# A change to a kernel

A Trainium2 kernel in raw Bass for eight cores. Each change is traced through the code before it is run; then its result is given, and at the end why.

## The inputs

From the reference program:

~~~python
D_MODEL = 1024
BATCH = 4
SEQ = 4096
DEPTH = 1
MEM_LEN = 256
POOL_WINDOWS = (2, 4, 8, 16)
POOL_GROUPS = 4
POOL_GROUP_DIM = D_MODEL // 8
POOL_WIDTH = POOL_GROUPS * POOL_GROUP_DIM
RET_HEADS = 4
RET_QK_DIM = D_MODEL // 8
RET_V_DIM = D_MODEL // 4
RET_QK_WIDTH = RET_HEADS * RET_QK_DIM
RET_V_WIDTH = RET_HEADS * RET_V_DIM
RET_CHUNK = 128
ROPE_BASE = 10000.0
XA_HEADS = 4
XA_HEAD_DIM = D_MODEL // 8
XA_WIDTH = XA_HEADS * XA_HEAD_DIM
N_BRANCHES = 3
IN_WIDTHS = (POOL_WIDTH, RET_QK_WIDTH, RET_QK_WIDTH, RET_V_WIDTH, RET_V_WIDTH, XA_WIDTH, N_BRANCHES * D_MODEL)
N_GROUPS = 4
EXPERTS_PER_GROUP = 8
TOP_K = 2
D_EXPERT = D_MODEL // 4
LN_EPS = 1e-5
ALPHA = (2.0 * DEPTH) ** 0.25
BETA = (8.0 * DEPTH) ** -0.25
kernel_name = 'hybrid_pool_retention_memory_hmoe'
~~~

The reference program's inputs, by name, type and shape, before any split over the cores:

~~~text
x: float32 [4, 4096, 1024]
mem: float32 [4, 256, 1024]
positions: int32 [4, 4096]
w_in: float32 [1, 1024, 7168]
w_pool_grp: float32 [1, 4, 128, 128]
pool_scale: float32 [1, 512]
ret_gn_w: float32 [1, 4, 256]
w_mem_kv: float32 [1, 1024, 1024]
w_br_pool: float32 [1, 512, 1024]
w_br_ret: float32 [1, 1024, 1024]
w_br_xa: float32 [1, 512, 1024]
w_out: float32 [1, 1024, 1024]
ln1_w: float32 [1, 1024]
ln1_b: float32 [1, 1024]
w_grp_router: float32 [1, 1024, 4]
b_grp_router: float32 [1, 4]
w_exp_router: float32 [1, 1024, 32]
b_exp_router: float32 [1, 32]
w_exp_gate: float32 [1, 4, 8, 1024, 256]
w_exp_up: float32 [1, 4, 8, 1024, 256]
w_exp_down: float32 [1, 4, 8, 256, 1024]
ln2_w: float32 [1, 1024]
ln2_b: float32 [1, 1024]
~~~

## The kernel

This version passes the check below. Parts that the changes do not touch are left out, as marked.

~~~python
from contextlib import ExitStack
import numpy as np
import concourse.bass as bass
import concourse.mybir as mybir
from concourse.bass_utils import run_bass_kernel_spmd
F32 = mybir.dt.float32
BF16 = mybir.dt.bfloat16
I32 = mybir.dt.int32
ALU = mybir.AluOpType
AF = mybir.ActivationFunctionType
AX = mybir.AxisListType
D = 1024
SEQ = 4096
T = 2048
NT = 16
# ... lines 16 to 22 left out
NSLOT = 6
# ... lines 24 to 29 left out
COL_POOL, COL_Q, COL_K, COL_V, COL_G, COL_XQ, COL_GATE = 0, 512, 1024, 1536, 2560, 3584, 4096
EARLY = ("wk", "wv0", "wv1", "wq", "wg0", "wg1", "gt1a", "gt1b", "wbr0", "wbr1", "wxq", "wmk", "wmv", "wpool", "gt0a", "gt0b", "gt2a",
         "gt2b", "wbp", "wbx", "wo0", "wo1")
def build_program():
# ... lines 34 to 44 left out
    pool_scale = din("pool_scale", [128, 4])
# ... lines 46 to 55 left out
    c_misc = din("c_misc", [128, 96])
# ... lines 57 to 60 left out
    wb_gu = nc.dram_tensor("wb_gu", [NEXP * 128, 4096], BF16, kind="Internal").ap()
    wb_d = nc.dram_tensor("wb_d", [NEXP * 128, 2048], BF16, kind="Internal").ap()
    c_ident = din("c_ident", [128, 128])
    c_invf = din("c_invf", [128, 64])
    c_mask = din("c_mask", [128, 128])
    c_ret = din("c_ret", [128, 76])
    c_invcnt = din("c_invcnt", [128, 4, 16])
    y_out = nc.dram_tensor("y_out", [T, D], F32, kind="ExternalOutput").ap()
    with ExitStack() as es:
# ... lines 70 to 74 left out
        M = sb("M", [128, 8, T], BF16)
        ACC = sb("ACC", [128, NT, D], F32)
        ring = [sb(f"ring{i}", [128, 4096], BF16) for i in range(NSLOT)]
        UN = sb("UN", [128, 3072], F32)
        lnw = sb("lnw", [128, D], F32)
        lnb = sb("lnb", [128, D], F32)
        identb = sb("identb", [128, 128], BF16)
        invf = sb("invf", [128, 64], F32)
        cret = sb("cret", [128, 76], F32)
        invcnt = sb("invcnt", [128, 4, 16], F32)
        pscale = sb("pscale", [128, 4], F32)
# ... lines 86 to 97 left out
        cmisc = sb("cmisc", [128, 96], F32)
# ... lines 99 to 107 left out
        pcol1 = cmisc[:, 13:14]
        jrow = cmisc[:, 16:16 + NDYN]
        e256 = cmisc[:, 32:64]
        dbase = cmisc[:, 64:96]
        h4 = lambda ap: ap.rearrange("p (h c) -> p h c", h=4)
        kdp = cret[:, 0:64]
        kdec = cret[:, 64:68]
        eps2 = cret[:, 68:72]
        mhalf = cret[:, 72:76]
        mask = small[:, 128:256]
        S = h4(lnw[:])
        S_bf = [h4(lnb[:, i * 512:(i + 1) * 512].bitcast(BF16)) for i in range(2)]
# ... lines 120 to 125 left out
        Mb = M[:].rearrange("p k t -> p (k t)")
# ... lines 127 to 136 left out
        PB = [es.enter_context(nc.psum_tensor(f"pb{i}", [128, 1024], F32)) for i in range(4)]
        def bank(i):
            return PB[i // 2][:, (i % 2) * 512:(i % 2) * 512 + 512]
        def bank_bf(i):
            return bank(i).bitcast(BF16)
        xT = A[:]
        SC0 = 32768
        Z = acc_bf16(0, 8 * T).rearrange("p (k t) -> p k t", k=8)
        XP = acc_bf16(SC0, NT * D).rearrange("p (t d) -> p t d", t=NT)
        place_ap = [r[:] for r in ring] + [acc_bf16(SC0 + i * 8192, 4096) for i in range(4)]
        tab_own = UN[:].rearrange("p (t c) -> p t c", t=NT)
        tab_prev = m_f32(0, NT * 192).rearrange("p (t c) -> p t c", t=NT)
# ... lines 149 to 157 stand in the diff
                       "wo0": 0, "wo1": 3}
        exp_place = [4, 5, 1, 2, 0, 3]
        units = []
# ... lines 161 to 191 left out
        def w8(name):
            return place(name).rearrange("p (k n) -> p k n", k=8)
# ... lines 194 to 199 left out
        done_with = {"wk": (s_kq, NT), "wv0": (s_v, NT), "wv1": (s_v, NT), "wq": (s_kq, NT), "wg0": (s_g, NT), "wg1": (s_g, NT),
                     "gt1a": (s_gt1, 16), "gt1b": (s_gt1, 32), "wbr0": (s_br1, 16), "wbr1": (s_br1, 32), "wpool": (s_u, 16),
                     "gt0a": (s_gt02, 32), "gt0b": (s_gt02, 64), "gt2a": (s_gt02, 32), "gt2b": (s_gt02, 64),
                     "wbp": (s_br02, 64), "wbx": (s_br02, 64), "wmk": (s_km, 4), "wmv": (s_vm, 2), "wxq": (s_xq, 16),
# ... lines 204 to 210 left out
        s_id, s_ct, s_pos, s_con, s_gnw = sem("ident"), sem("iota_utri"), sem("pos"), sem("consts"), sem("gnw")
# ... lines 212 to 214 left out
        s_tabd, s_tab, s_ini = sem("tabd"), sem("tab"), sem("ini")
        s_t12, s_t34, s_sub, s_kr, s_kd = sem("t12"), sem("t34"), sem("ksub"), sem("krot"), sem("kd")
        s_gp = sem("gsum")
        s_qkr, s_tp, s_qkT, s_sc, s_smk, s_vd = sem("qkrot"), sem("tp"), sem("qkT"), sem("sc"), sem("smk"), sem("vd")
        s_kv, s_S, s_Sbf, s_y, s_yt = sem("kv"), sem("S"), sem("Sbf"), sem("y"), sem("yt")
        s_sg, s_sgw, s_Z = sem("sg"), sem("sgw"), sem("Z")
        s_nm, s_rstd, s_yn, s_yret = sem("normsteps"), sem("rstd"), sem("yn"), sem("yret")
        s_sig1, s_mm1, s_sig, s_mm, s_Ma, s_M = sem("sig1"), sem("mm1"), sem("sig"), sem("mm"), sem("Ma"), sem("M")
        s_ub, s_tail, s_ps, s_step, s_grp, s_yp, s_pool = sem("ub"), sem("tail"), sem("pooled"), sem("pstep"), sem("grp"), sem("yp"), sem("pool")
        s_mem, s_KmT, s_Vm, s_xqT, s_se, s_mx, s_ex = sem("mem"), sem("KmT"), sem("Vm"), sem("xqT"), sem("scores"), sem("max"), sem("exp_")
# ... lines 225 to 235 left out
        s_st = [sem(f"st{i}") for i in range(4)]
        def sp_consts(e):
# ... lines 238 to 244 stand in the diff
        def act_table(e, which):
            e.wait_ge(s_tabd, 5 * which + 5)
            e.activation(out=tabs[1 - which][:, :, 0:128], in_=tmpA, func=AF.Sin, scale=float(-2.0 * np.pi)).then_inc(s_tab, 1)
            e.wait_ge(s_tab, 2 * which + 1)
            e.copy(out=tabs[1 - which][:, :, 128:192], in_=tabs[1 - which][:, :, 0:64]).then_inc(s_tab, 1)
        def dve_table(e, which, part):
            if part == 0:
                e.tensor_tensor(out=tmpA[:, :, 0:64], in0=posf[:, 1 - which, :].unsqueeze(2).broadcast_to([128, NT, 64]),
                                in1=invf[:].unsqueeze(1).broadcast_to([128, NT, 64]), op=ALU.mult).then_inc(s_tabd, 1)
# ... lines 254 to 261 left out
            else:
                e.scalar_tensor_tensor(out=tmpA, in0=tmpA, scalar=0.5, in1=tmpA, op0=ALU.is_gt, op1=ALU.subtract).then_inc(s_tabd, 1)
# ... lines 264 to 270 stand in the diff
            e.tensor_copy(out=wr_hif, in_=wr_hi[:]).then_inc(s_ini, 1)
            e.wait_ge(s_ini, 3)
            e.tensor_tensor(out=wr_lo[:], in0=wr32, in1=wr_hif, op=ALU.subtract).then_inc(s_ini, 1)
# ... lines 274 to 293 left out
        def pe_prev_k(e, t):
# ... lines 295 to 299 left out
            wv = w8("wk")
            for k in range(8):
                ins = e.matmul(bank(t % 2), lhsT=Z[:, k, t * 128:(t + 1) * 128], rhs=wv[:, k, :], start=(k == 0), stop=(k == 7))
            ins.then_inc(s_k, 1)
        def pe_prev_G(e, t):
            e.wait_ge(s_kd, t + 1)
            for c in range(4):
                ins = e.matmul(bank(2 + c), lhsT=XP[:, t, c * 128:(c + 1) * 128], rhs=kd[:, t, :], start=(t == 0), stop=(t == NT - 1))
            if t == NT - 1:
                ins.then_inc(s_gp, 1)
        def pe_prev(e):
# ... lines 311 to 321 left out
            for c in range(4, 8):
                for t in range(NT):
                    ins = e.matmul(bank(G_bank[c]), lhsT=XP[:, t, c * 128:(c + 1) * 128], rhs=kd[:, t, :], start=(t == 0), stop=(t == NT - 1))
                ins.then_inc(s_gp, 1)
        def pe_prev_S(e):
# ... lines 327 to 330 left out
            for h in range(4):
                wv = w8(("wv0", "wv1")[h // 2])
                for k in range(8):
                    ins = e.matmul(bank(2 + h)[:, 0:256], lhsT=G(k)[:, h * 128:(h + 1) * 128], rhs=wv[:, k, (h % 2) * 256:(h % 2) * 256 + 256],
                                   start=(k == 0), stop=(k == 7))
            ins.then_inc(s_S0, 1)
        def act_xp(e, t):
            e.wait_ge(s_xtp, t + 1)
            if t == NT - 1:
                e.copy(out=xTh[:], in_=tr_bank(t)[:, :, 112:128])
            e.copy(out=Z[:, :, t * 128:(t + 1) * 128], in_=tr_bank(t)).then_inc(s_xT, 1)
# ... lines 342 to 346 left out
            ins.then_inc(s_kd, 1)
        def act_prev(e):
# ... lines 349 to 355 stand in the diff
                    act_xp(e, t + 2)
                if t == 10:
                    act_table(e, 1)
            for c in (0, 2, 4, 6):
                e.wait_ge(s_gp, max(1, c - 2))
                if c == 4:
                    e.wait_ge(s_k, NT)
# ... lines 363 to 368 stand in the diff
        def dve_prev_rot(e, t):
            src = h4(bank(t % 2))
# ... lines 371 to 378 left out
            e.tensor_tensor(out=t12, in0=src, in1=cs1, op=ALU.mult).then_inc(s_t12, 1)
            e.tensor_tensor(out=pt34, in0=src, in1=cs2, op=ALU.mult).then_inc(s_t34, 1)
            e.wait_ge(s_t12, t + 1)
            e.tensor_tensor(out=t12[:, :, 0:64], in0=t12[:, :, 0:64], in1=t12[:, :, 64:128], op=ALU.subtract).then_inc(s_sub, 1)
            e.wait_ge(s_t34, t + 1)
# ... lines 384 to 400 stand in the diff
                e.tensor_copy(out=G(c), in_=bank(G_bank[c])).then_inc(s_kr, 1)
        h8 = lambda ap: ap.rearrange("p (h c) -> p h c", h=8)
        t12 = h8(m_f32(0, 1024))
        t34 = h8(m_f32(4096, 1024))
        qk = h8(m_bf16(8192, 1024))
        vd = [h4(m_bf16(10240 + i * 2048, 1024)) for i in range(2)]
# ... lines 407 to 417 left out
        kqps, yps, vps = PB[0], h4(PB[1][:]), h4(PB[2][:])
        tp6 = bank_bf(6).rearrange("p (k c) -> p k c", k=8)
        yt7 = bank_bf(7).rearrange("p (k c) -> p k c", k=8)
        sc7 = h4(bank(7))
# ... lines 422 to 425 left out
        def pe_two(e, t, pr, names, ready):
            for hf in range(2):
                if ready:
                    e.wait_ge(*landed(names[hf]))
                wv = w8(names[hf])
# ... lines 431 to 438 left out
        def pe_tp(e, t):
            e.wait_ge(s_qkr, t + 1)
            for h in range(8):
                ins = e.transpose(out=tp6[:, h, :], in_=qk[:, h, :], identity=identb[:])
            ins.then_inc(s_tp, 1)
        def pe_yT(e, t):
            e.wait_ge(s_yret, t + 1)
            for k in range(8):
                ins = e.transpose(out=yt7[:, k, :], in_=yret[:, k * 128:(k + 1) * 128], identity=identb[:])
            ins.then_inc(s_yt, 1)
        def pe_own(e):
# ... lines 450 to 453 left out
            e.wait_ge(s_S, 1)
            pe_two(e, 0, 2, ("wv0", "wv1"), False).then_inc(s_v, 1)
# ... lines 456 to 465 stand in the diff
                e.wait_ge(s_qkT, t + 1)
                if t >= 2:
                    e.wait_ge(s_Z, t - 1)
# ... lines 469 to 471 left out
                if t + 1 < NT:
                    e.wait_ge(s_S, t + 2)
                    pe_two(e, t + 1, 2, ("wv0", "wv1"), False).then_inc(s_v, 1)
                    e.wait_ge(s_t34, NT + t + 2)
                else:
                    e.wait_ge(s_sg, t)
                pe_two(e, t, 0, ("wg0", "wg1"), t == 0).then_inc(s_g, 1)
                e.wait_ge(s_smk, t + 1)
                e.wait_ge(s_Sbf, t + 1)
                if t > 0:
                    e.wait_ge(s_yn, t)
                for h in range(4):
                    e.matmul(yps[:, h, :], lhsT=smk[:, h, :], rhs=vd[t % 2][:, h, :], start=True, stop=False)
                    ins = e.matmul(yps[:, h, :], lhsT=qkT[:, h, :], rhs=S_bf[t % 2][:, h, :], start=False, stop=True)
                ins.then_inc(s_y, 1)
                if t + 1 < NT:
# ... lines 488 to 495 stand in the diff
                e.wait_ge(s_y, t - 1)
            for h in range(4):
                ins = e.activation(out=vd[t % 2][:, h, :], in_=vps[:, h, :], func=AF.Identity, scale=kdec[:, h:h + 1])
            ins.then_inc(s_vd, 1)
        def act_yn(e, t):
# ... lines 501 to 505 left out
            ins.then_inc(s_yn, 1)
        def act_Z(e, t):
            e.wait_ge(s_yt, t + 1)
            e.copy(out=Z[:, :, t * 128:(t + 1) * 128], in_=yt7).then_inc(s_Z, 1)
        def act_own(e):
            act_S0(e)
            act_vd(e, 0)
            for t in range(NT):
# ... lines 514 to 516 left out
                e.copy(out=qkT, in_=tp6).then_inc(s_qkT, 1)
                if t >= 2:
                    act_Z(e, t - 2)
# ... lines 520 to 523 left out
                e.wait_ge(s_g, t + 1)
                if t > 0:
                    e.wait_ge(s_sgw, t)
# ... lines 527 to 533 stand in the diff
            cs2 = tab_own[:, t, 0:128].unsqueeze(1).broadcast_to([128, 8, 128])
            n = NT + t + 1
            e.wait_ge(s_kq, t + 1)
# ... lines 537 to 540 left out
            e.tensor_tensor(out=t12, in0=src, in1=cs1, op=ALU.mult).then_inc(s_t12, 1)
            e.tensor_tensor(out=t34, in0=src, in1=cs2, op=ALU.mult).then_inc(s_t34, 1)
            e.wait_ge(s_t12, n)
            if t > 0:
                e.wait_ge(s_tp, t)
                e.wait_ge(s_kv, t)
            e.tensor_tensor(out=qk[:, :, 0:64], in0=t12[:, :, 0:64], in1=t12[:, :, 64:128], op=ALU.subtract)
            e.wait_ge(s_t34, n)
            e.tensor_tensor(out=qk[:, :, 64:128], in0=t34[:, :, 0:64], in1=t34[:, :, 64:128], op=ALU.add).then_inc(s_qkr, 1)
        def dve_norm(e, t):
# ... lines 551 to 553 left out
            ins.then_inc(s_nm, 1)
            e.wait_ge(s_nm, 4 * t + 1)
            for h in range(4):
# ... lines 557 to 563 stand in the diff
            e.scalar_tensor_tensor(out=nm, in0=mv[:, :, 0], scalar=-1.0, in1=rstd, op0=ALU.mult, op1=ALU.mult).then_inc(s_nm, 1)
        def pool_rstd(e, t):
            e.wait_ge(s_nm, 4 * t + 3)
            if t > 0:
                e.wait_ge(s_yn, t)
            e.tensor_tensor(out=rstd, in0=ve, in1=mhalf, op=ALU.pow).then_inc(s_rstd, 1)
        def dve_yret(e, t):
            e.wait_ge(s_yn, t + 1)
            e.wait_ge(s_sgw, t + 1)
            if t > 0:
                e.wait_ge(s_yt, t)
            e.tensor_tensor(out=yret, in0=yn, in1=sgw, op=ALU.mult).then_inc(s_yret, 1)
        def dve_own(e):
            e.wait_ge(s_tab, 4)
            e.wait_ge(s_gp, 5)
            dve_rot(e, 0)
# ... lines 580 to 592 stand in the diff
                    e.wait_ge(s_y, t)
                e.tensor_tensor(out=smk, in0=sc7, in1=mask.unsqueeze(1).broadcast_to([128, 4, 128]), op=ALU.mult).then_inc(s_smk, 1)
# ... lines 595 to 600 stand in the diff
            if t >= 2:
                e.wait_ge(s_y, t - 1)
            for h in range(4):
                ins = e.tensor_scalar(out=S_bf[t % 2][:, h, :], in0=S[:, h, :], scalar1=GAMC[h], scalar2=None, op0=ALU.mult)
            ins.then_inc(s_Sbf, 1)
        def pool_sgw(e, t):
            e.wait_ge(s_sg, t + 1)
# ... lines 608 to 611 left out
            for i in range(2):
                ins = e.tensor_tensor(out=sgw[:, i * 512:(i + 1) * 512], in0=sg[:, i * 512:(i + 1) * 512], in1=gnw[i], op=ALU.mult)
            ins.then_inc(s_sgw, 1)
        memT = UN[:, 0:1024].bitcast(BF16).rearrange("p (k m) -> p k m", k=8)
        KmT = UN[:, 1024:1536].bitcast(BF16).rearrange("p (h m) -> p h m", h=4)
# ... lines 617 to 655 stand in the diff
        P = h4(acc_f32(XA0, 1024))
        Pn = acc_bf16(XA0 + 4096, 1024)
        pT = acc_bf16(XA0 + 6144, 1024).rearrange("p (q s) -> p q s", q=8)
# ... lines 659 to 663 left out
        rs = [small[:, 64 + i * 4:68 + i * 4] for i in range(2)]
        scps = h4(PB[1][:])
        pt4 = bank_bf(4).rearrange("p (q s) -> p q s", q=8)
# ... lines 667 to 690 stand in the diff
                e.wait_ge(*landed("wxq"))
                e.wait_ge(s_sig1, 32)
            if n >= 2:
                e.wait_ge(s_xqT, n - 1)
            for k in range(8):
                ins = e.matmul(bank(n % 2), lhsT=w8("wxq")[:, k, h * 128:(h + 1) * 128], rhs=xT[:, k, g * 512:(g + 1) * 512],
                               start=(k == 0), stop=(k == 7))
            ins.then_inc(s_xq, 1)
        def pe_sc(e, i):
            if i % 4 == 0:
# ... lines 701 to 707 stand in the diff
                ins = e.matmul(scps[:, h, :], lhsT=xqT[i // 4 % 2][:, h, (i % 4) * 128:(i % 4) * 128 + 128], rhs=KmT[:, h, :], start=True, stop=True)
            ins.then_inc(s_se, 1)
# ... lines 710 to 716 stand in the diff
                ins = e.transpose(out=pt4[:, q, :], in_=Pn[:, q * 128:(q + 1) * 128], identity=identb[:])
            ins.then_inc(s_pt, 1)
        def pe_pv(e, i):
# ... lines 720 to 722 left out
            for h in range(4):
                for c in range(2):
                    ins = e.matmul(pv5[:, h, :], lhsT=Vm[:, c, h * 128:(h + 1) * 128], rhs=pT[:, 2 * h + c, :], start=(c == 0), stop=(c == 1))
            ins.then_inc(s_pv, 1)
        def pe_pool(e, i):
            gi, g = i // NG, i % NG
# ... lines 729 to 735 stand in the diff
                if i >= 2:
                    e.wait_ge(s_yp, i - 1)
                for k in range(8):
                    ins = e.matmul(bank(7)[:, 0:16], lhsT=wpv[:, k, gi * 128:(gi + 1) * 128], rhs=xTh[:, k, :], start=(k == 0), stop=(k == 7))
            for k in range(8):
                ins = e.matmul(bank(6), lhsT=wpv[:, k, gi * 128:(gi + 1) * 128], rhs=xT[:, k, g * 512:(g + 1) * 512],
                               start=(k == 0), stop=(k == 7))
            ins.then_inc(s_u, 1)
        def pe_grp(e, i):
# ... lines 745 to 749 left out
            e.matmul(bank(7), lhsT=wgrp_b[:, i // NG, :], rhs=pooled, start=True, stop=True).then_inc(s_grp, 1)
# ... lines 751 to 765 left out
        def act_xq(e, n):
# ... lines 767 to 770 left out
            e.activation(out=xqT[g % 2][:, h, :], in_=bank(n % 2), func=AF.Copy, scale=XSC).then_inc(s_xqT, 1)
# ... lines 772 to 778 left out
        def act_pool(e, i):
# ... lines 780 to 789 left out
            e.copy(out=ub[0][:, 16:UW], in_=bank(6)).then_inc(s_ub, 1)
        def act_tail(e, i):
            if i % NG < NG - 1:
                e.wait_ge(s_step, i + 1)
                e.wait_ge(s_ps, i + 1)
                e.copy(out=ub[0][:, 0:16], in_=ub[0][:, UW - 16:UW]).then_inc(s_tail, 1)
        def act_yp(e, i):
            gi, g = i // NG, i % NG
            e.wait_ge(s_grp, i + 1)
            e.activation(out=YP[:, gi, g * 512:(g + 1) * 512], in_=bank(7), func=AF.Identity, scale=pscale[:, gi:gi + 1]).then_inc(s_yp, 1)
        def act_yx(e, i):
            e.wait_ge(s_pv, i + 1)
            e.copy(out=YX[:, :, i * 128:(i + 1) * 128], in_=pv5).then_inc(s_yx, 1)
        def act_xa(e):
            e.wait_ge(s_yn, NT)
            e.wait_ge(s_S, NT)
# ... lines 806 to 834 left out
        def pool_pn(e, i):
# ... lines 836 to 838 left out
            e.tensor_tensor(out=h4(Pn), in0=P, in1=rs[i % 2].unsqueeze(2).broadcast_to([128, 4, 256]), op=ALU.mult).then_inc(s_pn, 1)
# ... lines 840 to 844 left out
        def dve_pool(e, i):
            gi, g = i // NG, i % NG
            e.wait_ge(s_ub, i + 1)
            if i > 0:
                e.wait_ge(s_ps, i)
            cur = 0
            for s_ in range(gi + 1):
                sh = 1 << s_
                nxt = 1 if cur != 1 else 2
                ins = e.tensor_tensor(out=ub[nxt][:, sh:UW], in0=ub[cur][:, sh:UW], in1=ub[cur][:, 0:UW - sh], op=ALU.add)
                if s_ < gi:
                    ins.then_inc(s_pool, 1)
                    e.wait_ge(s_pool, own())
                cur = nxt
            ins.then_inc(s_step, 1)
            e.wait_ge(s_step, i + 1)
            if i > 0:
                e.wait_ge(s_grp, i)
            ins = e.scalar_tensor_tensor(out=pooled, in0=ub[cur][:, 16:UW], scalar=float(1.0 / WINS[gi]), in1=ub[0][:, 16:UW],
                                         op0=ALU.mult, op1=ALU.subtract)
            if g == 0:
                ins.then_inc(s_pool, 1)
                e.wait_ge(s_pool, own())
                e.tensor_tensor(out=ub[cur][:, 16:32], in0=ub[cur][:, 16:32], in1=invcnt[:, gi, :], op=ALU.mult).then_inc(s_pool, 1)
                e.wait_ge(s_pool, own())
                ins = e.tensor_tensor(out=pooled[:, 0:16], in0=ub[cur][:, 16:32], in1=ub[0][:, 16:32], op=ALU.subtract)
            ins.then_inc(s_ps, 1)
        def dve_xa(e):
            e.wait_ge(s_yn, NT)
            for i in range(18):
                if i < 16:
                    dve_max(e, i)
# ... lines 877 to 884 stand in the diff
            e.wait_ge(s_yx, 16)
            e.wait_ge(s_yp, 16)
            e.wait_ge(*landed("wbp"))
            e.wait_ge(*landed("wbx"))
            for it in range(32):
                j, g = it // 4, it % 4
                cols = slice(g * 512, (g + 1) * 512)
                jc = slice((j % 4) * 128, (j % 4) * 128 + 128)
                for br in range(2):
                    n = 2 * it + br
                    b = n % 4
                    gn = (("gt0a", "gt0b"), ("gt2a", "gt2b"))[br][it // 16]
                    if it % 16 == 0:
# ... lines 898 to 900 left out
                    for k in range(8):
                        ins = e.matmul(bank(b), lhsT=w8(gn)[:, k, jc], rhs=xT[:, k, cols], start=(k == 0), stop=(k == 7))
# ... lines 903 to 905 left out
                    for k in range(4):
                        ins = e.matmul(bank(4 + b), lhsT=w4(("wbp", "wbx")[br])[:, k, j * 128:(j + 1) * 128], rhs=(YP, YX)[br][:, k, cols],
                                       start=(k == 0), stop=(k == 3))
                    ins.then_inc(s_br02, 1)
        def act_merge02(e):
            e.wait_ge(s_pn, 16)
            e.wait_ge(s_pt, 16)
            for n in range(64):
# ... lines 914 to 916 left out
                e.activation(out=sig[n % 4], in_=bank(n % 4), func=AF.Sigmoid).then_inc(s_sig, 1)
        def dve_merge02(e):
            e.wait_ge(s_yp, 16)
            e.wait_ge(s_ps, 16)
            for it in range(32):
                j, g = it // 4, it % 4
                cols = slice(g * 512, (g + 1) * 512)
                for br in range(2):
                    n = 2 * it + br
                    e.wait_ge(s_br02, n + 1)
                    e.wait_ge(s_sig, n + 1)
                    if it >= 2:
                        e.wait_ge((s_Ma, s_M)[br], it - 1)
                    e.tensor_tensor(out=tm[n % 4], in0=bank(4 + n % 4), in1=sig[n % 4], op=ALU.mult).then_inc(s_mm, 1)
                for br in range(2):
                    n = 2 * it + br
                    e.wait_ge(s_mm, n + 1)
                    if br == 1:
                        e.wait_ge(s_Ma, it + 1)
                    e.tensor_tensor(out=M[:, j, cols], in0=M[:, j, cols], in1=tm[n % 4], op=ALU.add).then_inc((s_Ma, s_M)[br], 1)
# ... lines 937 to 948 left out
        def sp_out(e):
            e.wait_ge(s_yx, 16)
            e.wait_ge(s_se, 16)
            e.dma_start(out=lnw[:], in_=ln1_w.partition_broadcast(128)).then_inc(s_lnw, 16)
            e.dma_start(out=lnb[:], in_=ln1_b.partition_broadcast(128)).then_inc(s_lnw, 16)
# ... lines 954 to 1006 left out
        def act_out(e):
            act_out_sqrt(e, 0)
            act_out_norm(e, 0)
            for t in range(NT):
# ... lines 1011 to 1015 left out
                e.copy(out=hib, in_=buf).then_inc(s_hib, 1)
                e.wait_ge(s_hib, t + 1)
                e.copy(out=ACC[:, t, :], in_=hib).then_inc(s_accc, 1)
# ... lines 1019 to 1025 left out
                e.copy(out=x1T[:, :, t * 128:(t + 1) * 128], in_=bank_bf(4 + 2 * (t % 2)).rearrange("p (k c) -> p k c", k=8)).then_inc(s_x1T, 1)
        def dve_out_res(e, t):
# ... lines 1028 to 1031 left out
            e.scalar_tensor_tensor(out=buf, in0=buf, scalar=ALPHA, in1=PB[t % 2][:], op0=ALU.mult, op1=ALU.add).then_inc(s_res, 1)
# ... lines 1033 to 1042 left out
        def dve_out_rstd(e, t):
# ... lines 1044 to 1047 left out
            e.scalar_tensor_tensor(out=nmr, in0=mv1[:, 0:1], scalar=-1.0, in1=r1, op0=ALU.mult, op1=ALU.mult).then_inc(s_nmr, 1)
        def dve_out_w(e, t):
# ... lines 1050 to 1052 left out
            e.tensor_tensor(out=xo[t % 2], in0=xo[t % 2], in1=lnw[:], op=ALU.mult).then_inc(s_lw, 1)
        def dve_out_b(e, t):
            e.wait_ge(s_lw, t + 1)
            e.tensor_tensor(out=xo[t % 2], in0=xo[t % 2], in1=lnb[:], op=ALU.add).then_inc(s_x1, 1)
# ... lines 1057 to 1118 left out
        XGT = [Ab[:, 8192 + i * 2048:8192 + (i + 1) * 2048].rearrange("p (k s) -> p k s", k=8) for i in range(2)]
# ... lines 1120 to 1132 left out
        def dve_sort(e):
# ... lines 1134 to 1140 left out
            e.scalar_tensor_tensor(out=tg, in0=Lgs, scalar=0.0, in1=io4, op0=ALU.is_equal, op1=ALU.mult).then_inc(s_sort, 1)
# ... lines 1142 to 1146 left out
            e.tensor_tensor(out=E4Mg, in0=E4, in1=oh.unsqueeze(3).broadcast_to([128, NT, 4, 8]), op=ALU.mult).then_inc(s_sort, 1)
# ... lines 1148 to 1150 left out
            for src, m, eq, ii, mk in ((sel, m1, eq1, i1, mk1), (sel2, m2, eq2, i2, mk2)):
                if src is sel2:
                    e.scalar_tensor_tensor(out=sel2, in0=mk1, scalar=-1.0e30, in1=sel, op0=ALU.mult, op1=ALU.add).then_inc(s_sort, 1)
# ... lines 1154 to 1158 left out
                e.tensor_tensor(out=eq, in0=eq, in1=io8, op=ALU.mult).then_inc(s_sort, 1)
# ... lines 1160 to 1190 left out
            e.scalar_tensor_tensor(out=Dv, in0=exf, scalar=128.0, in1=dbase, op0=ALU.mult, op1=ALU.add).then_inc(s_sort, 1)
# ... lines 1192 to 1224 left out
            e.scalar_tensor_tensor(out=ldst, in0=lps[:, NCOL:2 * NCOL], scalar=128.0, in1=ldd, op0=ALU.mult, op1=ALU.add).then_inc(s_sort, 1)
# ... lines 1226 to 1234 left out
            e.scalar_tensor_tensor(out=idw[:], in0=edyn, scalar=128.0, in1=pcol0.broadcast_to([128, NDYN]), op0=ALU.mult, op1=ALU.add).then_inc(s_idx, 1)
# ... lines 1236 to 1245 left out
            e.tensor_tensor(out=w1, in0=w1, in1=pgrp, op=ALU.mult).then_inc(s_sort, 1)
            e.wait_ge(s_sort, step())
            e.tensor_tensor(out=w2, in0=e2, in1=w1, op=ALU.mult).then_inc(s_idx, 1)
# ... lines 1249 to 1316 left out
        def evict_trans(e, u, odd):
            for s, c in enumerate(cols_of[u]):
# ... lines 1319 to 1325 left out
                dst = XGT[u % 2][:, :, s * 128:(s + 1) * 128]
                if odd:
                    e.tensor_copy(out=dst, in_=pt).then_inc(s_xgD, 1)
                else:
                    e.copy(out=dst, in_=pt).then_inc(s_xgA, 1)
# ... lines 1331 to 1363 left out
        def evict_down(e, u, odd):
            for c in cols_of[u]:
# ... lines 1366 to 1373 left out
                else:
                    e.copy(out=yb[q % NYB], in_=PB[1 + q % 2][:]).then_inc(s_ybA, 1)
# ... lines 1376 to 1385 left out
        def act_moe(e):
            evict_trans(e, 0, 0)
            for i in range(NU + 1):
                if i + 1 < NU:
                    evict_trans(e, i + 1, 0)
                if i < NU:
# ... lines 1392 to 1395 left out
                    e.activation(out=sa[i % 2][:, :, 0:n], in_=bank(0).rearrange("p (c n) -> p c n", c=2)[:, :, 0:n], func=AF.Silu).then_inc(s_sa, 1)
                if i > 0:
                    evict_down(e, i - 1, 0)
        def dve_moe(e):
            evict_trans(e, 0, 1)
            for i in range(NU + 1):
                if i + 1 < NU:
                    evict_trans(e, i + 1, 1)
                if i < NU:
# ... lines 1405 to 1409 left out
                    e.tensor_tensor(out=hT[i % 2][:, :, 0:n], in0=bank(1).rearrange("p (c n) -> p c n", c=2)[:, :, 0:n],
                                    in1=sa[i % 2][:, :, 0:n], op=ALU.mult).then_inc(s_hT, 1)
# ... lines 1412 to 1451 left out
        def dve_final(e):
            e.wait_ge(s_idx, 3)
            e.wait_ge(s_lnw, 64)
            for i in range(NT + 2):
                if i < NT:
                    a = ACC[:, i, :]
                    for k, w in ((0, w1), (1, w2)):
# ... lines 1459 to 1463 left out
                        e.scalar_tensor_tensor(out=a, in0=YL[b], scalar=w[:, i:i + 1], in1=a, op0=ALU.mult, op1=ALU.add).then_inc(s_fa, 1)
                if 0 < i <= NT:
# ... lines 1466 to 1468 left out
                    e.tensor_scalar(out=nmean, in0=sm, scalar1=-1.0 / D, scalar2=None, op0=ALU.mult).then_inc(s_fd, 1)
# ... lines 1470 to 1472 left out
                    e.tensor_tensor(out=nm_, in0=nmean, in1=r_, op=ALU.mult).then_inc(s_fd, 1)
                if i > 1:
# ... lines 1475 to 1477 left out
                    e.tensor_tensor(out=o, in0=o, in1=lnw[:], op=ALU.mult).then_inc(s_fw, 1)
                    e.wait_ge(s_fw, t + 1)
                    e.tensor_tensor(out=o, in0=o, in1=lnb[:], op=ALU.add).then_inc(s_fb, 1)
# ... lines 1481 to 1492 left out
        def pool_cast(e, n):
            for _ in range(n):
# ... lines 1495 to 1497 left out
                dst = wb_d[rows, :] if part == 2 else wb_gu[rows, part * 2048:(part + 1) * 2048]
                e.dma_start(out=dst, in_=src).then_inc(s_wc[ei // 8], 16)
        def pool_front(e):
# ... lines 1501 to 1511 left out
            e.wait_ge(s_ini, 4)
# ... lines 1513 to 1531 left out
        def pool_prog(e):
# ... lines 1533 to 1538 left out
            e.dma_start(out=memT, in_=memT_in.rearrange("p (k m) -> p k m", k=8)).then_inc(s_mem, 16)
            for it in range(32):
                e.wait_ge(s_mm1, it + 1)
# ... lines 1542 to 1553 left out
            for it in range(32):
                e.wait_ge(s_M, it + 1)
# ... lines 1556 to 1581 left out
        def sp_prog(e):
# ... lines 1583 to 1590 left out
            e.dma_start(out=lnw[:], in_=ln2_w.partition_broadcast(128)).then_inc(s_lnw, 16)
            e.dma_start(out=lnb[:], in_=ln2_b.partition_broadcast(128)).then_inc(s_lnw, 16)
# ... lines 1593 to 1644 left out
def _consts(hf):
# ... lines 1646 to 1663 left out
    c["c_invcnt"] = np.tile(ic[None, :, :], (128, 1, 1)).astype(np.float32)
# ... lines 1665 to 1676 left out
def kernel(x, mem, positions, w_in, w_pool_grp, pool_scale, ret_gn_w, w_mem_kv, w_br_pool, w_br_ret,
# ... lines 1678 to 1684 left out
    cols = {"wpool": COL_POOL, "wq": COL_Q, "wk": COL_K, "wv0": COL_V, "wv1": COL_V + 512, "wg0": COL_G, "wg1": COL_G + 512, "wxq": COL_XQ,
# ... lines 1686 to 1727 left out
~~~

## The check

Each version is built for the chip and then run in the instruction-level simulator with its race detector on. The run must end, and the outputs must be finite and agree with the reference within bounds. A version can fail by a data race, a semaphore race, a deadlock, NaN or inf, wrong values, a read of memory that it has not written, or a refusal by the build. The simulator fills memory that was never written with NaN and refuses most reads of bytes that still belong to an earlier tile.

## Change 1, to the kernel above

~~~diff
--- before.py
+++ after.py
@@ -149,9 +149,9 @@
         tabs = (tab_own, tab_prev)
         tmpA = ring[3][:].bitcast(F32).rearrange("p (t c) -> p t c", t=NT)
         tmpI = ring[4][:].bitcast(I32).rearrange("p (t c) -> p t c", t=NT)
-        wgrp_f = ring[5][:].bitcast(F32)[:, 0:512].rearrange("p (g d) -> p g d", g=4)
-        wr32 = ring[5][:].bitcast(F32)[:, 800:1088].rearrange("p (k n) -> p k n", k=8)
-        wr_hif = ring[5][:].bitcast(F32)[:, 512:800].rearrange("p (k n) -> p k n", k=8)
+        wgrp_f = lnw[:, 0:512].rearrange("p (g d) -> p g d", g=4)
+        wr32 = lnw[:, 512:800].rearrange("p (k n) -> p k n", k=8)
+        wr_hif = lnb[:, 0:288].rearrange("p (k n) -> p k n", k=8)
         early = list(EARLY)
         early_place = {"wk": 0, "wv0": 1, "wv1": 2, "wq": 3, "wg0": 4, "wg1": 5, "gt1a": 6, "gt1b": 7, "wbr0": 8, "wbr1": 9,
                        "wxq": 0, "wmk": 1, "wmv": 2, "wpool": 3, "gt0a": 4, "gt0b": 5, "gt2a": 6, "gt2b": 7, "wbp": 1, "wbx": 2,
@@ -238,7 +238,8 @@
             e.dma_start(out=posi[:, 0, :], in_=pos_own).then_inc(s_pos, 16)
             e.dma_start(out=posi[:, 1, :], in_=pos_prev).then_inc(s_pos, 16)
             e.dma_start(out=invf[:], in_=c_invf).then_inc(s_pos, 16)
-            for dst, src_ in ((cret[:], c_ret), (mask, c_mask), (invcnt[:], c_invcnt), (pscale[:], pool_scale), (cmisc[:], c_misc),
+            e.dma_start(out=cret[:], in_=c_ret).then_inc(s_pos, 16)
+            for dst, src_ in ((mask, c_mask), (invcnt[:], c_invcnt), (pscale[:], pool_scale), (cmisc[:], c_misc),
                               (wr32, w_router.rearrange("(k p) n -> p k n", p=128)), (br32[:], b_router[0].partition_broadcast(128)),
                               (wgrp_f, w_pool_grp.rearrange("g c d -> c g d"))):
                 e.dma_start(out=dst, in_=src_).then_inc(s_con, 16)
@@ -264,7 +265,7 @@
         def dve_consts(e):
             e.memset(onesb[:], 1.0)
             e.memset(epsT[:], LN_EPS)
-            e.wait_ge(s_con, 128)
+            e.wait_ge(s_con, 112)
             e.tensor_copy(out=wgrp_b[:], in_=wgrp_f)
             e.tensor_copy(out=wr_hi[:], in_=wr32).then_inc(s_ini, 1)
             e.wait_ge(s_ini, 2)
@@ -349,7 +350,7 @@
             act_xp(e, 0)
             act_xp(e, 1)
             act_table(e, 0)
-            e.wait_ge(s_con, 128)
+            e.wait_ge(s_pos, 64)
             for t in range(NT):
                 act_kd(e, t)
                 if t + 2 < NT:
@@ -363,6 +364,7 @@
                 e.copy(out=G(c), in_=bank(G_bank[c])).then_inc(s_xT, 1)
         def act_S0(e):
             e.wait_ge(s_S0, 1)
+            e.wait_ge(s_ini, 4)
             for h in range(4):
                 ins = e.copy(out=S[:, h, :], in_=bank(2 + h)[:, 0:256])
             ins.then_inc(s_S, 1)
@@ -384,17 +386,17 @@
             e.wait_ge(s_sub, t + 1)
             e.tensor_tensor(out=t12[:, :, 64:128], in0=pt34[:, :, 0:64], in1=pt34[:, :, 64:128], op=ALU.add).then_inc(s_kr, 1)
         def dve_prev(e):
-            e.wait_ge(s_pos, 48)
+            e.wait_ge(s_pos, 64)
             e.tensor_copy(out=posf[:], in_=posi[:]).then_inc(s_ini, 1)
             e.wait_ge(s_ini, 1)
             for part in range(5):
                 dve_table(e, 0, part)
-            dve_consts(e)
             e.wait_ge(s_tab, 2)
             for t in range(NT):
                 dve_prev_rot(e, t)
                 if t % 2 == 0 and t < 10:
                     dve_table(e, 1, t // 2)
+            dve_consts(e)
             e.wait_ge(s_kd, NT)
             for c in (1, 3, 5, 7):
                 e.wait_ge(s_gp, max(1, c - 2))
@@ -456,10 +458,10 @@
             pe_tp(e, 0)
             for t in range(NT):
                 e.wait_ge(s_vd, t + 1)
-                for h in range(4):
-                    ins = e.matmul(vps[:, h, :], lhsT=qk[:, 4 + h, :], rhs=vd[t % 2][:, h, :], start=True, stop=True)
-                ins.then_inc(s_kv, 1)
                 if t + 1 < NT:
+                    for h in range(4):
+                        ins = e.matmul(vps[:, h, :], lhsT=qk[:, 4 + h, :], rhs=vd[t % 2][:, h, :], start=True, stop=True)
+                    ins.then_inc(s_kv, 1)
                     if t > 0:
                         e.wait_ge(s_sg, t)
                     pe_kq(e, t + 1)
@@ -488,8 +490,6 @@
                     pe_tp(e, t + 1)
                 if t > 0:
                     pe_yT(e, t - 1)
-            e.wait_ge(s_Z, NT - 1)
-            pe_yT(e, NT - 1)
         def act_vd(e, t):
             e.wait_ge(s_v, t + 1)
             if t >= 2:
@@ -527,7 +527,6 @@
                 e.activation(out=sg, in_=PB[0][:], func=AF.Silu).then_inc(s_sg, 1)
             act_Z(e, NT - 2)
             act_yn(e, NT - 1)
-            act_Z(e, NT - 1)
         def dve_rot(e, t):
             src = h8(PB[0][:])
             cs1 = tab_own[:, t, 64:192].unsqueeze(1).broadcast_to([128, 8, 128])
@@ -557,7 +556,10 @@
                 ins = e.bn_aggr(out=mv[:, h, :], in_=stt[:, h, :])
             ins.then_inc(s_nm, 1)
             e.wait_ge(s_nm, 4 * t + 2)
+            if t > 0:
+                e.wait_ge(s_rstd, t)
             e.tensor_tensor(out=ve, in0=mv[:, :, 1], in1=eps2, op=ALU.add).then_inc(s_nm, 1)
+        def dve_nm(e, t):
             if t > 0:
                 e.wait_ge(s_yn, t)
             e.wait_ge(s_rstd, t + 1)
@@ -580,13 +582,16 @@
             for t in range(NT):
                 if t > 0:
                     dve_norm(e, t - 1)
-                e.wait_ge(s_kv, t + 1)
-                e.wait_ge(s_S, t + 1)
-                e.wait_ge(s_Sbf, t + 1)
                 if t + 1 < NT:
+                    e.wait_ge(s_kv, t + 1)
+                    e.wait_ge(s_S, t + 1)
+                    e.wait_ge(s_Sbf, t + 1)
                     for h in range(4):
                         ins = e.scalar_tensor_tensor(out=S[:, h, :], in0=S[:, h, :], scalar=GAMC[h], in1=vps[:, h, :], op0=ALU.mult, op1=ALU.add)
                     ins.then_inc(s_S, 1)
+                if t > 0:
+                    dve_nm(e, t - 1)
+                if t + 1 < NT:
                     dve_rot(e, t + 1)
                 e.wait_ge(s_sc, t + 1)
                 if t > 0:
@@ -595,6 +600,7 @@
                 if t > 0:
                     dve_yret(e, t - 1)
             dve_norm(e, NT - 1)
+            dve_nm(e, NT - 1)
             dve_yret(e, NT - 1)
         def pool_Sbf(e, t):
             e.wait_ge(s_S, t + 1)
@@ -617,39 +623,46 @@
         Vm = UN[:, 1536:2048].bitcast(BF16).rearrange("p (c n) -> p c n", c=2)
         sig1 = [UN[:, 2048 + i * 512:2560 + i * 512] for i in range(2)]
         def pe_merge1(e):
-            e.wait_ge(s_Z, NT)
             for it in range(32):
                 j, g, b = it // 4, it % 4, it % 2
                 cols = slice(g * 512, (g + 1) * 512)
+                if it == 3:
+                    e.wait_ge(s_Z, NT - 1)
+                    pe_yT(e, NT - 1)
+                if it < 4:
+                    e.wait_ge(s_Z, 4 * it + 4)
                 jc = slice((j % 4) * 128, (j % 4) * 128 + 128)
                 gn, bn = ("gt1a", "gt1b")[it // 16], ("wbr0", "wbr1")[it // 16]
                 if it % 16 == 0:
                     e.wait_ge(*landed(gn))
                     e.wait_ge(*landed(bn))
-                if it >= 2:
-                    e.wait_ge(s_sig1, it - 1)
+                e.wait_ge(*((s_sig1, it - 1) if it >= 2 else (s_sg, NT)))
                 for k in range(8):
                     ins = e.matmul(bank(b), lhsT=w8(gn)[:, k, jc], rhs=xT[:, k, cols], start=(k == 0), stop=(k == 7))
                 ins.then_inc(s_gt1, 1)
                 if it >= 2:
                     e.wait_ge(s_mm1, it - 1)
                 for k in range(8):
-                    ins = e.matmul(bank(2 + b), lhsT=w8(bn)[:, k, jc], rhs=Z[:, k, cols], start=(k == 0), stop=(k == 7))
+                    ins = e.matmul(bank(4 + b), lhsT=w8(bn)[:, k, jc], rhs=Z[:, k, cols], start=(k == 0), stop=(k == 7))
                 ins.then_inc(s_br1, 1)
         def act_merge1(e):
             e.wait_ge(s_qkr, NT)
             for it in range(32):
+                if it == 3:
+                    act_Z(e, NT - 1)
                 e.wait_ge(s_gt1, it + 1)
                 if it >= 2:
                     e.wait_ge(s_mm1, it - 1)
                 e.activation(out=sig1[it % 2], in_=bank(it % 2), func=AF.Sigmoid).then_inc(s_sig1, 1)
         def dve_merge1(e):
-            e.wait_ge(s_yt, NT)
+            e.wait_ge(s_yn, NT)
             for it in range(32):
                 j, g, b = it // 4, it % 4, it % 2
+                if it == 7:
+                    e.wait_ge(s_yt, NT)
                 e.wait_ge(s_br1, it + 1)
                 e.wait_ge(s_sig1, it + 1)
-                e.tensor_tensor(out=M[:, j, g * 512:(g + 1) * 512], in0=bank(2 + b), in1=sig1[b], op=ALU.mult).then_inc(s_mm1, 1)
+                e.tensor_tensor(out=M[:, j, g * 512:(g + 1) * 512], in0=bank(4 + b), in1=sig1[b], op=ALU.mult).then_inc(s_mm1, 1)
         XA0 = SC0 + 16384
         YX, YP = Z[:, 0:4, :], Z[:, 4:8, :]
         xqT = [h4(t_[:].bitcast(BF16)) for t_ in (lnw, lnb)]
@@ -667,24 +680,26 @@
         pv5 = h4(bank(5))
         def pe_mem(e):
             e.wait_ge(s_mem, 16)
+            e.wait_ge(s_Z, NT)
+            e.wait_ge(s_yn, NT)
             e.wait_ge(*landed("wmk"))
             for h in range(4):
                 for k in range(8):
-                    ins = e.matmul(bank(4 + h)[:, 0:256], lhsT=w8("wmk")[:, k, h * 128:(h + 1) * 128], rhs=memT[:, k, :], start=(k == 0), stop=(k == 7))
+                    ins = e.matmul(bank((6, 7, 2, 3)[h])[:, 0:256], lhsT=w8("wmk")[:, k, h * 128:(h + 1) * 128], rhs=memT[:, k, :], start=(k == 0), stop=(k == 7))
                 ins.then_inc(s_km, 1)
             e.wait_ge(*landed("wmv"))
             for c in range(2):
                 e.wait_ge(s_KmT, c + 1)
                 for k in range(8):
-                    ins = e.matmul(bank(4 + c), lhsT=memT[:, k, c * 128:(c + 1) * 128], rhs=w8("wmv")[:, k, :], start=(k == 0), stop=(k == 7))
+                    ins = e.matmul(bank(6 + c), lhsT=memT[:, k, c * 128:(c + 1) * 128], rhs=w8("wmv")[:, k, :], start=(k == 0), stop=(k == 7))
                 ins.then_inc(s_vm, 1)
         def act_mem(e):
             for h in range(4):
                 e.wait_ge(s_km, h + 1)
-                e.copy(out=KmT[:, h, :], in_=bank(4 + h)[:, 0:256]).then_inc(s_KmT, 1)
+                e.copy(out=KmT[:, h, :], in_=bank((6, 7, 2, 3)[h])[:, 0:256]).then_inc(s_KmT, 1)
             for c in range(2):
                 e.wait_ge(s_vm, c + 1)
-                e.copy(out=Vm[:, c, :], in_=bank(4 + c)).then_inc(s_Vm, 1)
+                e.copy(out=Vm[:, c, :], in_=bank(6 + c)).then_inc(s_Vm, 1)
         def pe_xq(e, n):
             g, h = n // 4, n % 4
             if n == 0:
@@ -701,7 +716,6 @@
                 e.wait_ge(s_xqT, i + 4)
             if i == 0:
                 e.wait_ge(s_KmT, 4)
-                e.wait_ge(s_mm1, 32)
             else:
                 e.wait_ge(s_ex, i)
             for h in range(4):
@@ -710,7 +724,7 @@
         def pe_pt(e, i):
             e.wait_ge(s_pn, i + 1)
             if i == 0:
-                e.wait_ge(s_Vm, 2)
+                e.wait_ge(s_mm1, 32)
             else:
                 e.wait_ge(s_pT, i)
             for q in range(8):
@@ -729,7 +743,7 @@
             wpv = w8("wpool")
             if i == 0:
                 e.wait_ge(*landed("wpool"))
-                e.wait_ge(s_KmT, 4)
+                e.wait_ge(s_Vm, 2)
             else:
                 e.wait_ge(s_ub, i)
             if g == 0:
@@ -877,8 +891,8 @@
                 if 1 <= i <= 16:
                     dve_pT(e, i - 1)
                 if i < 16:
+                    dve_pool(e, i)
                     dve_rs(e, i)
-                    dve_pool(e, i)
         sig = [acc_f32(XA0 + i * 2048, 512) for i in range(4)]
         tm = [acc_bf16(XA0 + 8192 + i * 1024, 512) for i in range(4)]
         def pe_merge02(e):
~~~

### Trace

1. The hunks in order.
   - Staging: `wgrp_f`, `wr32` move from `ring[5]` to `lnw` columns 0:512 and 512:800; `wr_hif` moves to `lnb` 0:288.
   - `sp_consts`: `cret` moves from `s_con` to `s_pos`.
   - `dve_consts`: waits 112. `act_prev`: `s_pos` 64 instead of `s_con` 128. `act_S0`: new wait `s_ini` 4. `dve_prev`: `s_pos` 64, `dve_consts` after the rotation loop.
   - `pe_own`: no kv matmul at t=15; last `pe_yT` removed. `act_own`: last `act_Z` removed.
   - `dve_norm` split into `dve_norm` and `dve_nm`; `dve_own` reordered, last S waits dropped.
   - merge1: branch banks 2,3 become 4,5; the last transpose and Z eviction go to it=3; DVE waits `s_yt` at it=7.
   - `pe_mem`/`act_mem`: banks 6,7,2,3, then 6,7. First-trip waits of `pe_sc`, `pe_pt`, `pe_pool` change. `dve_xa`: `dve_pool` before `dve_rs`.

2. Counts. `s_con` now has mask, invcnt, pscale, cmisc, wr32, br32, wgrp: 7 × 16 = 112. `s_pos` has four DMAs: 64. Both waits take the full total, so no partial count can satisfy them. No stale wait on 128 or 48 is printed.

3. Who else touches `lnw` and `lnb` early? `S` is `lnw` and `S_bf` is `lnb`. `wr32` takes 8 × 36 = 288 columns, so it fits. `s_ini` runs 1 (posf), 2 (wr_hi), 3 (wr_hif), 4 (wr_lo). The `wgrp_b` copy precedes these on the VectorE queue, which the Trainium skill's TensorE page calls strict FIFO. `act_S0` has `e.wait_ge(s_ini, 4)` before writing `S`, and `pool_Sbf` waits for `s_S`. Both staging areas are dead by then. The home of `pt34` is left out, so an alias there cannot be examined.

4. Does late `dve_consts` starve a reader? `act_kd` needs only `cret`, covered by `s_pos` 64. `mask` is read in `dve_own`, after `dve_consts` on the same queue. `pscale` is read by ACT after `act_S0`, hence behind the 112. Pool has `e.wait_ge(s_ini, 4)` in `pool_front`, now satisfied only after sixteen rotations. A cycle would require those rotations to need something Pool issues after that wait; its neighbours are left out, so this stays a residual risk.

5. Does skipping kv at t=15 leave a short count? `s_kv` ends at 15. `dve_rot(15)` asks for 15, and `dve_own` asks t+1 only for t ≤ 14, at most 15. `s_S` is 1 + 15 = 16, which meets `act_xa`, `pool_Sbf(15)`, and `pe_two(15)` at t=14. The waits gone from DVE at t=15 guarded only the S update. Overwriting `lnw` by `xqT` comes after `s_yn` 16, which follows y(15), for which PE waited `s_Sbf` 16.

6. The split norm. Each tile still adds four to `s_nm`: stats, aggr, ve, nm. At t=1 DVE runs norm(0) to count 3, updates S, then nm(0) to 4, before norm(1) waits on 5. At the end norm(15) takes 61..63 and nm(15) 64. `ve` reuse waits `s_rstd` t; `nm` reuse waits `s_yn` t. Could the S update block what Pool needs? `pool_rstd(t-1)` needs 4(t-1)+3, already issued by norm(t-1), and `pool_Sbf(t)` needs S t+1 from the previous trip, so either Pool order of these two advances. kv(t) at PE needs `s_vd` t+1 and does not itself wait for yn(t-1). No cycle appears.

7. merge1, it=0: `s_Z` 4 covers tokens 0..511, and `s_sg` 16 frees banks 0,1. Banks 4,5 held `vps`; ACT's read is covered by `s_vd` 16 and DVE's S update at t=14 by `s_S` 16. it=1 wants 8, it=2 wants 12; all are below 15, which ACT reaches in `act_own`.
   At it=3 PE waits `s_Z` 15, transposes yret(15) into bank 7, then waits `s_Z` 16. ACT at it=3 calls `act_Z(15)` before waiting `s_gt1` 4, so the eviction does not wait for the matmul it releases. `s_yret` 16 comes at the end of `dve_own`, before DVE merges. ACT at it=2 needs `s_mm1` 1, which DVE gives from it=0. Bank 7's earlier score read is closed by PE's `s_smk` 16.

8. Does DVE overwrite live M bytes? Trip it writes bytes it×1024 to it×1024+1023. Trips 0..6 stay below 7168, within `t12` (0..4095) and `t34` (4096..8191), DVE's own scratch. `qk` starts at 8192 and `vd` at 10240; `s_yn` 16 also implies y(15) finished. `s_yt` 16 is taken at it=7, before the write nears any other buffer. The exact offset of `yret` is left out, but `t12` and `t34` are rewritten on every rotation, which makes sharing there implausible.

9. `pe_mem`: could `s_Z` 16 hang if it ran before merge1? The earlier version wrote bank 7 without waiting for `act_Z(15)` itself and depended on merge1's opening `s_Z` 16, so its place is after merge1. Bank 6 was released by `s_qkT` 16, bank 7 by `s_Z` 16, banks 2,3 by `s_yn` 16, which follows DVE's statistics. Vm reuses banks 6 and 7 after `s_KmT` 1 and 2, exactly h=0 and h=1.

10. Attention waits. `scps` is banks 2,3: the K reads finish with `s_KmT` 4. The dropped `s_mm1` 32 protected the old branch banks. `pt4` is bank 4 and now waits `s_mm1` 32; that also precedes `pv5` in bank 5 through `s_pT`. `pe_pool` uses 6,7 and waits `s_Vm` 2.
    Does PV still see Vm written? `pe_pt` no longer waits for `s_Vm`. The path is through `s_pn` 1, which follows rs(0) and exp(0) on ACT; with `act_mem` ahead of `act_xa` on ACT's FIFO, the Vm copies precede it. That call order is left out. `pe_pool(0)`'s explicit wait is a second likely order.
    `P` at byte 49152 overlays `wbr0`; its reader is PE, whose score matmuls follow merge1.

11. `dve_pool(i)` before `dve_rs(i)`: pool(i) needs `s_ub` i+1 and `s_grp` i. rs(i) feeds pt(i), and pT is written in trip i+1. A cycle needs PE to put pt(i) ahead of pool(i) or grp(i-1), or ACT to hold act_pool(i) behind work using rs(i). The eighteen-trip skew suggests otherwise; `pe_xa` is left out. `dve_pool` does not touch `rs`, so the swap does not disturb that buffer.

12. Weighing. No printed line gives a certain fault. The riskiest access is the router staging in `lnw` against the state, closed by `e.wait_ge(s_ini, 4)` in `act_S0`; next is bank 7 at it=3, closed by the paired `s_Z` waits. If the forecast is wrong, a deadlock from the unseen order around the Pool wait or in `pe_xa` is the leading candidate, then a race on an unseen alias. The forecast is that the version passes.

Verdict before the run: it passes the check (chance of passing: 82 in 100).

### Result

The version passed the check. It also gave the right result on a Trainium2 chip.

## Why change 1 passed

A near version failed with a data race:

~~~text
PsumBankConflict: PSUM bank conflict (core 0): PE WRITE(pb0) and the earlier Activation READ(pb0) both use PSUM bank 0, partitions 0-31, and nothing orders them: the earlier instruction is Activation instruction #263 and engine PE is only synchronized with Activation instructions through #262.
Prior Instruction I-8822 : ACT Activation out=[dt.float32@M_set+4352:[[8192, 128], [1, 1024]]] in=[dt.float32@pb0_set:[[1024, 128], [1, 1024]], 0, 1, 0] func=ActivationFunctionType.Silu  update:S[s_sg]++1
[cut]
~~~

From that version to this one (the hunks that bear on the fault; 8 others are left out):

~~~diff
--- before.py
+++ after.py
@@ -637,6 +637,5 @@
                     e.wait_ge(*landed(gn))
                     e.wait_ge(*landed(bn))
-                if it >= 2:
-                    e.wait_ge(s_sig1, it - 1)
+                e.wait_ge(*((s_sig1, it - 1) if it >= 2 else (s_sg, NT)))
                 for k in range(8):
                     ins = e.matmul(bank(b), lhsT=w8(gn)[:, k, jc], rhs=xT[:, k, cols], start=(k == 0), stop=(k == 7))
@@ -645,14 +644,14 @@
                     e.wait_ge(s_mm1, it - 1)
                 for k in range(8):
-                    ins = e.matmul(bank(2 + b), lhsT=w8(bn)[:, k, jc], rhs=Z[:, k, cols], start=(k == 0), stop=(k == 7))
+                    ins = e.matmul(bank(4 + b), lhsT=w8(bn)[:, k, jc], rhs=Z[:, k, cols], start=(k == 0), stop=(k == 7))
                 ins.then_inc(s_br1, 1)
         def act_merge1(e):
             e.wait_ge(s_qkr, NT)
             for it in range(32):
+                if it == 3:
+                    act_Z(e, NT - 1)
                 e.wait_ge(s_gt1, it + 1)
                 if it >= 2:
                     e.wait_ge(s_mm1, it - 1)
-                if it == 3:
-                    act_Z(e, NT - 1)
                 e.activation(out=sig1[it % 2], in_=bank(it % 2), func=AF.Sigmoid).then_inc(s_sig1, 1)
         def dve_merge1(e):
~~~

The easiest place to break was the start of `pe_merge1`. The old opening `e.wait_ge(s_Z, NT)` did hidden work: `act_Z(e, NT - 1)` stood after the last `Silu` on the ScalarE queue, so that count also proved `PB[0]` had been read. Change 1 asks `s_Z` for only 4 at it=0, which proves nothing about the last `Silu`.

In `pe_own` the last trip waits `s_sg` 15, which covers Silu(14), not Silu(15). The matmul into `bank(0)` therefore needs its own wait: `e.wait_ge(*((s_sig1, it - 1) if it >= 2 else (s_sg, NT)))`. Trips 0 and 1 write banks 0 and 1, the two halves that this Silu reads.

The near version had a wait only for `it >= 2`. Its message names a PE write to `pb0` against the Silu read that updates `s_sg`, instruction #263, with PE synchronized through #262. The message and the PSUM page give the rule: two engines on one bank and quadrant must be ordered.

The near version had two further weaknesses, neither reported (not run). ACT waited `s_gt1` 4 before `act_Z` at it=3, while PE waited `s_Z` 16 before giving that count, a likely deadlock. Its branch matmuls at it=0 and 1 used banks 2 and 3, likely while norm work still read `yps`. This version moves `act_Z` first and uses banks 4 and 5.

The trace in hindsight. The forecast was right. Step 7 decided it: "`s_sg` 16 frees banks 0,1" is the very line the near version lacked, and the same step shows that `act_Z(15)` comes before the `s_gt1` 4 wait. It gave the `s_sg` 16 wait only half a sentence, and step 12 ranked `lnw` and bank 7 above it. No step that the verdict rests on is false. Step 3 overstates one point without harm: the `wgrp_b` copy precedes counts 2 to 4 of `s_ini`, not count 1, since `dve_prev` issues the `posf` copy first. Step 4 (Pool's wait at `s_ini` 4), step 9 (place of `pe_mem`, inferred from the old banks), step 10 (`act_mem` before `act_xa`), step 11 (`pe_xa` order) and the `yret` and `pt34` placements rested on left-out lines. The pass shows no deadlock or reported race from them in this run.

To carry over. When a phase's opening wait is loosened so that it can start early, list every PSUM bank it writes and find, for each, the last reader that the old wait covered only through another engine's queue order; each needs a wait that covers it, or the phase another bank, as banks 4 and 5 here.
